# A change to a kernel

A Trainium2 kernel in Tile for eight cores. Each change is traced through the code before it is run; then its result is given, and at the end why.

## The inputs

From the reference program:

~~~python
D_MODEL = 1024
BATCH = 1
SEQ = 1024
DEPTH = 1
N_META = 16
ATT_HEADS = 8
ATT_KV_HEADS = 2
ATT_GROUP = ATT_HEADS // ATT_KV_HEADS
HEAD_DIM = 64
WINDOW = 128
BLOCK = 128
RWKV_HEADS = 8
RWKV_HEAD_DIM = 64
RWKV_DIM = RWKV_HEADS * RWKV_HEAD_DIM
DECAY_LORA = 64
AAA_LORA = 64
GATE_LORA = 128
LN_X_EPS = 64e-5
N_BRANCH = 2
ATT_Q = ATT_HEADS * HEAD_DIM
ATT_KV = ATT_KV_HEADS * HEAD_DIM
ATT_COLS = ATT_Q + 2 * ATT_KV
RWKV_COLS = 3 * RWKV_DIM + DECAY_LORA + AAA_LORA + GATE_LORA
GATE_COLS = N_BRANCH * D_MODEL
IN_COLS = ATT_COLS + RWKV_COLS + GATE_COLS
N_GROUPS = 4
EXPERTS_PER_GROUP = 8
N_EXPERTS = N_GROUPS * EXPERTS_PER_GROUP
TOP_K = 2
D_EXPERT = 256
MOE_BLOCK = 128
NORM_EPS = 1e-6
kernel_name = "hybrid_swa_rwkv7_hiermoe_block"
_drawn_inputs = setup_float32
def setup_float32(seed: int = 0) -> dict:
    key = jax.random.key(0)
    ks = jax.random.split(key, 32)
    L, D = DEPTH, D_MODEL
    nrm = lambda k, shape, s: jax.random.normal(k, shape, jnp.float32) * s
    return {
        "x": nrm(ks[0], (BATCH, SEQ, D), 1.0),
        "meta_tokens": nrm(ks[1], (N_META, D), 1.0),
        "norm_mix_g": 1.0 + nrm(ks[2], (L, D), 0.05),
        "w_in": nrm(ks[3], (L, D, IN_COLS), D ** -0.5),
        "shift_mu": jax.random.uniform(ks[4], (L, RWKV_COLS), jnp.float32),
        "w0": jax.random.uniform(ks[5], (L, RWKV_DIM), jnp.float32, minval=-6.0, maxval=-1.0),
        "w_decay_up": nrm(ks[6], (L, DECAY_LORA, RWKV_DIM), DECAY_LORA ** -0.5),
        "a0": nrm(ks[7], (L, RWKV_DIM), 0.5),
        "w_aaa_up": nrm(ks[8], (L, AAA_LORA, RWKV_DIM), 0.5 * AAA_LORA ** -0.5),
        "w_gate_up": nrm(ks[9], (L, GATE_LORA, RWKV_DIM), GATE_LORA ** -0.5),
        "k_k": 0.85 + nrm(ks[10], (L, RWKV_DIM), 0.1),
        "k_a": 1.0 + nrm(ks[11], (L, RWKV_DIM), 0.1),
        "r_k": nrm(ks[12], (L, RWKV_HEADS, RWKV_HEAD_DIM), 0.1),
        "ln_x_g": 1.0 + nrm(ks[13], (L, RWKV_DIM), 0.1),
        "ln_x_b": nrm(ks[14], (L, RWKV_DIM), 0.01),
        "attn_sinks": nrm(ks[15], (L, ATT_HEADS), 1.0),
        "w_o_attn": nrm(ks[16], (L, ATT_Q, D), ATT_Q ** -0.5),
        "w_o_rwkv": nrm(ks[17], (L, RWKV_DIM, D), RWKV_DIM ** -0.5),
        "w_out": nrm(ks[18], (L, D, D), D ** -0.5),
        "norm_ffn_g": 1.0 + nrm(ks[19], (L, D), 0.05),
        "w_grp": nrm(ks[20], (L, D, N_GROUPS), D ** -0.5),
        "b_grp": nrm(ks[21], (L, N_GROUPS), 0.01),
        "w_exp": nrm(ks[22], (L, D, N_EXPERTS), D ** -0.5),
        "b_exp": nrm(ks[23], (L, N_EXPERTS), 0.01),
        "e_gate": nrm(ks[24], (L, N_EXPERTS, D, D_EXPERT), D ** -0.5),
        "e_up": nrm(ks[25], (L, N_EXPERTS, D, D_EXPERT), D ** -0.5),
        "e_down": nrm(ks[26], (L, N_EXPERTS, D_EXPERT, D), D_EXPERT ** -0.5),
        "norm_final_g": 1.0 + nrm(ks[27], (D,), 0.05),
    }
def setup_float32(seed=0):
    import zlib
    import numpy as np
    out = dict(_drawn_inputs(seed))
    spreads = {}
    factors = {'ln_x_b': 5.476, 'attn_sinks': 2.701, 'b_grp': 28.641, 'b_exp': 4.253}
    for name, (base, spread) in spreads.items():
        noise = np.random.default_rng([zlib.crc32(name.encode()), seed]).standard_normal(out[name].shape)
        drawn = base * np.exp(spread * noise) if base else spread * noise
        out[name] = __import__('jax').numpy.asarray(drawn.astype(out[name].dtype))
    for name, factor in factors.items():
        out[name] = (out[name] * factor).astype(out[name].dtype)
    return out
def setup_inputs():
    return {k: jnp.asarray(v).astype(jnp.bfloat16) for k, v in setup_float32(0).items()}
~~~

## The kernel

This version passes the check below. Parts that the changes do not touch are left out, as marked.

~~~python
import contextlib
import math
import concourse.bass as bass
import concourse.tile as tile
from concourse.kernels.custom_comms.operand import DstId, remote_transfer
from concourse.libnrt import PhysicalAddress, get_dma_mask_from_physical, logical_to_physical_core_id
from concourse import mybir
from concourse.kernels.custom_comms.mesh import tile_mesh_allgather_device, tile_mesh_alltoall_device
BF = mybir.dt.bfloat16
F32 = mybir.dt.float32
I32 = mybir.dt.int32
U32 = mybir.dt.uint32
A = mybir.AluOpType
# ... lines 14 to 16 left out
NEG_E = -0.5 * math.exp(-0.5)
# ... lines 18 to 22 left out
def kernel(tc, ins, outs):
    nc = tc.nc
    out = outs[0]
    V, S, G, T = nc.vector, nc.scalar, nc.gpsimd, nc.tensor
    pid = nc.partition_id()
    def bc(ap, shape):
        return ap.broadcast_to(shape)
    with (
# ... lines 31 to 35 left out
        tc.tile_pool(name="dram", bufs=1, space=bass.MemoryType.DRAM) as dp,
    ):
        def ps(shape, dt=F32):
            return psp.tile(shape, dt, tag="ps", name="ps", bufs=4)
        def pf(shape, dt=F32):
            return psp.tile(shape, dt, tag="pf", name="pf", bufs=2)
        def pk(shape, dt=F32):
            return psp.tile(shape, dt, tag="pk", name="pk", bufs=1)
# ... lines 44 to 51 left out
            def tile(self, *a, **k):
                return cur[0].tile(*a, **k)
        rw = _Rw()
        def sb(shape, dt, name, pool=None):
            if name in PERS:
                pool = pers
            elif name in ATT:
                pool = atp
            return (pool or cur[0]).tile(shape, dt, name=name)
# ... lines 61 to 69 left out
        for nm, n in (("norm_mix_g", 8), ("shift_mu", 14), ("w0", 4), ("a0", 4), ("k_k", 4), ("k_a", 4), ("r_k", 4), ("norm_ffn_g", 8)):
            src = ins[nm][0].rearrange("h d -> (h d)") if nm == "r_k" else ins[nm][0]
            nc.sync.dma_start(out=prow[r0:r0 + n, :], in_=src.rearrange("(m p) -> m p", p=128))
# ... lines 73 to 76 left out
        w_lup = sb([128, 512], BF, "w_lup", wts)
        w_gup = sb([128, 512], BF, "w_gup", wts)
        for lo, hi in ((1536, 1792), (512, 1024), (0, 512), (1024, 1536)):
            nc.sync.dma_start(out=w_rw[:, :, lo:hi], in_=w_in[:, :, 768 + lo:768 + hi])
            if lo == 512:
                nc.sync.dma_start(out=w_lup[0:64, :], in_=ins["w_decay_up"][0])
                nc.sync.dma_start(out=w_lup[64:128, :], in_=ins["w_aaa_up"][0])
# ... lines 84 to 87 left out
        def rowb(nm, ap, n):
            t = sb([128, n], BF, nm, cst)
# ... lines 90 to 111 left out
        ident = sb([128, 128], BF, "ident", cst)
        identf = sb([128, 128], F32, "identf", cst)
        ones_b = sb([128, 128], BF, "ones_b", cst)
        G.memset(ones_b[:], 1.0)
        G.affine_select(out=ident[:], in_=ones_b[:], pattern=[[1, 128]], compare_op=A.is_equal, fill=0.0, base=0, channel_multiplier=-1)
        ones = sb([128, 128], F32, "ones")
        G.memset(ones[:], 1.0)
        G.affine_select(out=identf[:], in_=ones[:], pattern=[[1, 128]], compare_op=A.is_equal, fill=0.0, base=0, channel_multiplier=-1)
        iotaF = sb([128, 128], F32, "iotaF", cst)
        iotaP = sb([128, 128], F32, "iotaP", cst)
        G.iota(iotaF[:], pattern=[[1, 128]], base=0, channel_multiplier=0, allow_small_or_imprecise_dtypes=True)
        G.iota(iotaP[:], pattern=[[0, 128]], base=0, channel_multiplier=1, allow_small_or_imprecise_dtypes=True)
        pidf = sb([128, 1], F32, "pidf", cst)
        G.tensor_copy(pidf[:], iotaF[:, bass.ds(pid, 1)])
        isz = sb([128, 1], F32, "isz", cst)
        G.tensor_scalar(out=isz[:], in0=pidf[:], scalar1=0.0, scalar2=None, op0=A.is_equal)
        nisz = sb([128, 1], F32, "nisz", cst)
        G.tensor_scalar(out=nisz[:], in0=isz[:], scalar1=-1.0, scalar2=1.0, op0=A.mult, op1=A.add)
        mhalf = sb([128, 8], F32, "mhalf", cst)
        V.memset(mhalf[:], -0.5)
        pp = ps([128, 50], BF)
        T.transpose(pp[:], prow[:], ident[0:50, 0:50])
        prm = sb([128, 50], F32, "prm", cst)
        V.tensor_copy(prm[:], pp[:])
        def pcol(nm, n):
            return prm[:, off[nm]:off[nm] + n]
        omm = sb([128, 14], F32, "omm", cst)
        V.tensor_scalar(out=omm[:], in0=pcol("shift_mu", 14), scalar1=-1.0, scalar2=1.0, op0=A.mult, op1=A.add)
        hw0 = sb([128, 8], F32, "hw0", cst)
        V.tensor_scalar(out=hw0[:], in0=prm[:, off["w0"]:off["w0"] + 8], scalar1=0.5, scalar2=None, op0=A.mult)
        hka = sb([128, 4], F32, "hka", cst)
        V.tensor_scalar(out=hka[:], in0=pcol("k_a", 4), scalar1=0.5, scalar2=None, op0=A.mult)
        xnT = sb([128, 8, 274], BF, "xnT")
        V.memset(xnT[:, :, 0:1], 0.0)
        gmix = pcol("norm_mix_g", 8)
        omh = sb([128, 4], F32, "omh", cst)
        V.tensor_scalar(out=omh[:], in0=hka[:], scalar1=-1.0, scalar2=1.0, op0=A.mult, op1=A.add)
# ... lines 149 to 156 left out
        for xt, n, lo, nm in ((x_own, 128, 18, "o"), (x_prev, 128, 146, "p"), (x_meta, 16, 1, "m")):
# ... lines 158 to 160 left out
            pt = ps([128, 8, 128], BF)
            for k in range(8):
                T.transpose(pt[:, k, 0:n], xn[0:n, k * 128:(k + 1) * 128], ident[0:n, 0:n])
            V.tensor_tensor(out=xnT[:, 0:4, lo:lo + n], in0=pt[:, 0:4, 0:n], in1=bc(gmix[:, 0:4].unsqueeze(2), [128, 4, n]), op=A.mult)
            if nm == "o":
                for k in range(4, 8):
                    S.activation(out=xnT[:, k, lo:lo + n], in_=pt[:, k, 0:n], func=AF.Copy, scale=gmix[:, k:k + 1])
            else:
                V.tensor_tensor(out=xnT[:, 4:8, lo:lo + n], in0=pt[:, 4:8, 0:n], in1=bc(gmix[:, 4:8].unsqueeze(2), [128, 4, n]), op=A.mult)
        hal = sb([128, 8, 1], F32, "hal")
        V.tensor_scalar(out=hal[:], in0=xnT[:, :, 273:274], scalar1=nisz[:], scalar2=None, op0=A.mult)
        V.scalar_tensor_tensor(out=xnT[:, :, 17:18], in0=xnT[:, :, 16:17], scalar=isz[:], in1=hal[:], op0=A.mult, op1=A.add)
        phase("ph1")
        mu = pcol("shift_mu", 14)
        def col_tile(m, dst):
            p_ = ps([128, 146])
            for k in range(8):
                T.matmul(p_[:], lhsT=w_rw[:, k, m * 128:(m + 1) * 128], rhs=xnT[:, k, 0:146], start=(k == 0), stop=(k == 7))
            c1 = rw.tile([128, 145], F32, name="c1", tag="c1", bufs=3)
            S.activation(out=c1[:], in_=p_[:, 1:146], func=AF.Identity, scale=omm[:, m:m + 1])
            V.scalar_tensor_tensor(out=dst, in0=p_[:, 0:145], scalar=mu[:, m:m + 1], in1=c1[:], op0=A.mult, op1=A.add)
        lxa = sb([128, 146], BF, "lxa")
# ... lines 183 to 203 stand in the diff
            n = 1
            for d_ in shape[1:]:
                n *= d_
# ... lines 207 to 210 left out
            if dt != F32:
                v = v.bitcast(dt)
            if len(shape) == 3:
# ... lines 214 to 223 stand in the diff
        shf = tmp([128, 8], I32)
        odd = tmp([128, 8], I32)
        G.iota(lsh[:], pattern=[[1, 8]], base=0, channel_multiplier=0)
        G.iota(iP[:], pattern=[[0, 8]], base=0, channel_multiplier=1)
        V.tensor_tensor(out=shf[:], in0=iP[:], in1=lsh[:], op=A.arith_shift_right)
        V.tensor_scalar(out=odd[:], in0=shf[:], scalar1=1, scalar2=None, op0=A.bitwise_and)
        shff = sb([128, 8], F32, "shff", cst)
        V.tensor_copy(shff[:], shf[:])
        sib = tmp([128, 8], F32)
        V.tensor_scalar(out=sib[:], in0=odd[:], scalar1=-1000.0, scalar2=1.0, op0=A.mult, op1=A.add)
        V.tensor_tensor(out=sib[:], in0=sib[:], in1=shff[:], op=A.add)
        lvm = sb([128, 7, 128], BF, "lvm", cst)
        iol = [iotaF] + [tmp([128, 128], F32) for _ in range(6)]
# ... lines 237 to 240 left out
        mm_meta = sb([128, 128], F32, "mm_meta", cst)
        V.scalar_tensor_tensor(out=mm_meta[:], in0=iol[4][:], scalar=shff[:, 4:5], in1=strictf[:], op0=A.is_equal, op1=A.mult)
        hones = sb([128, 2], BF, "hones", cst)
        V.tensor_scalar(out=hones[:], in0=iotaF[:, 0:2], scalar1=shff[:, 6:7], scalar2=None, op0=A.is_equal)
        bd64 = tmp([128, 128], F32)
        V.tensor_scalar(out=bd64[:], in0=iol[6][:], scalar1=shff[:, 6:7], scalar2=-1.0 / 64, op0=A.is_equal, op1=A.mult)
        cen = sb([128, 128], BF, "cen", cst)
        V.tensor_tensor(out=cen[:], in0=bd64[:], in1=identf[:], op=A.add)
        mbd = sb([128, 4, 2], F32, "mbd", cst)
        mcol = tmp([128, 4, 2], F32)
        G.iota(mcol[:], pattern=[[1, 4], [4, 2]], base=0, channel_multiplier=0, allow_small_or_imprecise_dtypes=True)
        V.tensor_scalar(out=mbd[:], in0=mcol[:], scalar1=shff[:, 4:5], scalar2=None, op0=A.is_equal)
        mg8 = sb([128, 8], F32, "mg8", cst)
        V.tensor_scalar(out=mg8[:], in0=iotaF[:, 0:8], scalar1=shff[:, 4:5], scalar2=None, op0=A.is_equal)
        id64 = sb([128, 64], F32, "id64", cst)
        V.tensor_tensor(out=id64[:], in0=identf[:, 0:64], in1=identf[:, 64:128], op=A.add)
        dist = tmp([128, 272], F32)
        dt_ = tmp([128, 128], F32)
        V.tensor_scalar(out=dt_[:], in0=iotaF[:], scalar1=-1.0, scalar2=pcolf, op0=A.mult, op1=A.add)
        V.scalar_tensor_tensor(out=dist[:, 0:128], in0=strictf[:], scalar=1e30, in1=dt_[:], op0=A.mult, op1=A.add)
        V.tensor_scalar(out=dist[:, 128:256], in0=dt_[:], scalar1=128.0, scalar2=None, op0=A.add)
        pm = tmp([128, 128], F32)
        V.tensor_scalar(out=pm[:], in0=strictf[:], scalar1=-1.0, scalar2=1.0, op0=A.mult, op1=A.add)
        V.tensor_scalar(out=pm[:], in0=pm[:], scalar1=isz[:], scalar2=None, op0=A.max)
        V.scalar_tensor_tensor(out=dist[:, 128:256], in0=pm[:], scalar=1e30, in1=dist[:, 128:256], op0=A.mult, op1=A.add)
        p128 = sb([128, 1], F32, "p128", cst)
        V.tensor_scalar(out=p128[:], in0=pidf[:], scalar1=128.0, scalar2=16.0, op0=A.mult, op1=A.add)
        V.tensor_scalar(out=dist[:, 256:272], in0=dt_[:, 0:16], scalar1=p128[:], scalar2=128.0, op0=A.add, op1=A.min)
        distb = sb([128, 272], BF, "distb", cst)
        V.tensor_copy(distb[:], dist[:])
# ... lines 271 to 280 stand in the diff
        nc.sync.dma_start(out=w_or[:], in_=ins["w_o_rwkv"][0].rearrange("(k p) d -> p k d", p=128))
        w_r = sb([128, 8, 36], BF, "w_r", wts)
        nc.sync.dma_start(out=w_r[:, :, 0:4], in_=ins["w_grp"][0].rearrange("(k p) d -> p k d", p=128))
        nc.sync.dma_start(out=w_r[:, :, 4:36], in_=ins["w_exp"][0].rearrange("(k p) d -> p k d", p=128))
        ffn_g = rowb("ffn_g", ins["norm_ffn_g"][0], 1024)
        rbias = sb([128, 36], BF, "rbias", cst)
# ... lines 287 to 307 stand in the diff
        S.activation(out=E2[:], in_=L[:], func=AF.Exp, scale=-1.0)
        R = (slice(None), slice(None), slice(1, 146))
# ... lines 310 to 323 stand in the diff
        kqm = sb([128, 4, 16], BF, "kqm")
# ... lines 325 to 413 stand in the diff
        for l in range(1, 7):
            n = 9 if l < 4 else 8
            AL.append(iv[:, o_:o_ + n * 128].rearrange("p (a b) -> p a b", b=128))
# ... lines 417 to 422 left out
        for a_, b_ in ((0, 4), (4, 9)):
            V.tensor_tensor(out=XB["XT", 0][:, a_:b_], in0=Mt[:, a_:b_, 0, :], in1=bc(lvm[:, 0:1, :], [128, b_ - a_, 128]), op=A.mult)
            V.tensor_tensor(out=XB["XT", 0][:, a_:b_], in0=XB["XT", 0][:, a_:b_], in1=bc(ident[:].unsqueeze(1), [128, b_ - a_, 128]), op=A.add)
            V.tensor_tensor(out=AL[1][:, a_:b_], in0=Mt[:, a_:b_, 0, :], in1=bc(lvm[:, 1:2, :], [128, b_ - a_, 128]), op=A.mult)
        for l in range(2, 7):
            n = 9 if l < 4 else 8
            G.tensor_tensor(out=AL[l][:, 0:n], in0=Mt[:, 0:n, 0, :], in1=bc(lvm[:, l:l + 1, :], [128, n, 128]), op=A.mult)
        def inv_p(g, l):
            a_, b_ = g
            px = ps([128, b_ - a_, 128])
            for u in range(a_, b_):
                T.matmul(px[:, u - a_], lhsT=AL[l][:, u], rhs=XB["X", (l + 1) % 2][:, u], start=True, stop=True)
            V.tensor_tensor(out=XB["Pp", l % 2][:, a_:b_], in0=px[:], in1=bc(ident[:].unsqueeze(1), [128, b_ - a_, 128]), op=A.add)
        def inv_x(g, l, dve):
            a_, b_ = g
            Pp, XT = XB["Pp", l % 2], XB["XT", (l + 1) % 2]
            if l < (3 if a_ == 8 else 6):
                px = ps([128, b_ - a_, 128])
                for u in range(a_, b_):
                    T.matmul(px[:, u - a_], lhsT=XT[:, u], rhs=Pp[:, u], start=True, stop=True)
                (V.tensor_copy if dve else S.copy)(out=XB["X", l % 2][:, a_:b_], in_=px[:])
            px = ps([128, b_ - a_, 128])
# ... lines 445 to 450 stand in the diff
        for a_, b_ in gA + gB + (gM,):
            px = ps([128, b_ - a_, 128])
            for u in range(a_, b_):
                T.matmul(px[:, u - a_], lhsT=XB["XT", 0][:, u], rhs=ident[:], start=True, stop=True)
            S.copy(out=XB["X", 0][:, a_:b_], in_=px[:])
        for g in gA:
            inv_p(g, 1)
        for l in range(1, 7):
# ... lines 459 to 463 left out
            for i in range(2):
                if l < 6:
                    inv_p(gA[i], l + 1)
# ... lines 467 to 472 stand in the diff
        def evac(dst, src):
            cyc[0] += 1
            if cyc[0] % 2:
# ... lines 476 to 492 stand in the diff
        bon = sb([128, 8], F32, "bon")
        V.tensor_copy(bon[:], pb[:])
        bv = sb([128, 8, 64], BF, "bv")
        pt = pk([128, 8, 64], BF)
        for m in range(4):
            T.transpose(pt[:, 2 * m:2 * m + 2, :].rearrange("p a b -> p (a b)"), vT[:, m, 18:146], ident[:])
        V.tensor_tensor(out=bv[:], in0=pt[:], in1=bc(bon[:].unsqueeze(2), [128, 8, 64]), op=A.mult)
        pgg = pk([128, 512])
        T.matmul(pgg[:], lhsT=sg[:], rhs=w_gup[:], start=True, stop=True)
        gg = sb([128, 512], BF, "gg")
        S.activation(out=gg[:], in_=pgg[:], func=AF.Copy, scale=0.5)
        ggl = sb([128, 512], BF, "ggl")
        bvg = sb([128, 512], BF, "bvg")
        G.tensor_tensor(out=ggl[:], in0=gg[:], in1=lnb_g[:], op=A.mult)
        G.tensor_tensor(out=bvg[:], in0=bv[:].rearrange("p a b -> p (a b)"), in1=lnb_b[:], op=A.add)
        G.tensor_tensor(out=bvg[:], in0=bvg[:], in1=gg[:], op=A.mult)
        pz = ps([128, 8, 64])
        for h in range(8):
            T.matmul(pz[:, h], lhsT=Mt[:, h, 2, :], rhs=Vt[:, h, :], start=True, stop=True)
        V.tensor_copy(Z[:, 0:8, 64:128], pz[:])
        pz = ps([128, 64])
        T.matmul(pz[:], lhsT=Mt[:, 8, 2, :], rhs=mtk[:, 0, :], start=True, stop=True)
        V.tensor_copy(Z[:, 8, 64:128], pz[:])
        W = sb([128, 9, 128], BF, "W")
        for a_, b_ in ((0, 4), (4, 8)):
            pw = ps([128, 4, 128])
            for u in range(a_, b_):
                T.matmul(pw[:, u - a_], lhsT=XTu(u), rhs=Z[:, u], start=True, stop=True)
            evac(W[:, a_:b_], pw[:])
        pw = ps([128, 64])
        T.matmul(pw[:], lhsT=XTu(8), rhs=Z[:, 8, 64:128], start=True, stop=True)
        evac(W[:, 8, 64:128], pw[:])
        phase("ph3")
        GH = sb([128, 2, 4, 64], BF, "GH")
        pg = ps([128, 4, 64])
        ph = ps([128, 4, 64])
        for h in range(8):
            m, p = h // 2, h % 2
            sl = slice(64 * p, 64 * p + 64)
            T.matmul(pg[sl, m, :], lhsT=W[:, h, 0:64], rhs=Bt[:, h, :], start=True, stop=True)
            T.matmul(ph[sl, m, :], lhsT=Bt[:, h, :], rhs=W[:, h, 64:128], start=True, stop=False)
            T.matmul(ph[sl, m, :], lhsT=Kt[:, h, :], rhs=Vt[:, h, :], start=False, stop=True)
        V.tensor_tensor(out=GH[:, 0], in0=pg[:], in1=dD[:], op=A.add)
        S.copy(out=GH[:, 1], in_=ph[:])
        GHa = sb([128, 8, 512], BF, "GHa")
        tile_mesh_allgather_device(tc, GHa[:], GH[:].rearrange("p a b c -> p (a b c)"), "R p f -> S p R f", replica_groups=GROUPS)
        def transpose_n(src, n, nm, pool=None, scale=None, pp_=None):
            t = sb([128, n, 128], BF, nm, pool)
            pt = (pp_ or ps)([128, n, 128], BF)
            for k in range(n):
                T.transpose(pt[:, k, :], src[:, k * 128:(k + 1) * 128], ident[:])
            if scale:
                S.activation(out=t[:], in_=pt[:], func=AF.Copy, scale=scale)
# ... lines 546 to 549 left out
        pq = pf([128, 4, 128])
        for m in range(4):
            for k in range(8):
                T.matmul(pq[:, m, :], lhsT=w_at[:, k, m * 128:(m + 1) * 128], rhs=xnT[:, k, 18:146], start=(k == 0), stop=(k == 7))
        S.copy(out=qT[:], in_=pq[:])
        kTa = sb([128, 274], BF, "kTa")
        pkx = pf([128, 274])
        for k in range(8):
            T.matmul(pkx[:], lhsT=w_at[:, k, 512:640], rhs=xnT[:, k, :], start=(k == 0), stop=(k == 7))
        S.copy(out=kTa[:], in_=pkx[:])
        kTs = sb([128, 274], BF, "kTs")
        S.copy(out=kTs[0:64], in_=pkx[64:128])
        S.copy(out=kTs[64:128], in_=pkx[0:64])
        va = sb([128, 2, 128], BF, "va")
        pv = pf([128, 3, 128])
        xm8 = sb([128, 8, 8, 16], BF, "xm8")
        G.tensor_copy(xm8[:], bc(xnT[:, :, 1:17].unsqueeze(2), [128, 8, 8, 16]))
        for i, lo in enumerate((18, 146)):
# ... lines 568 to 571 left out
        S.copy(out=va[:], in_=pv[:, 0:2])
        vbd = sb([128, 2, 4, 64], BF, "vbd")
        for g_ in range(2):
            V.tensor_tensor(out=vbd[:, g_], in0=bc(pv[:, 2, 64 * g_:64 * g_ + 64].unsqueeze(1), [128, 4, 64]), in1=bc(mg8[:, 4 * g_:4 * g_ + 4].unsqueeze(2), [128, 4, 64]), op=A.mult)
        gates = sb([128, 2048], BF, "gates")
        def gate(j):
# ... lines 578 to 580 left out
            S.activation(out=gates[:, j * 512:(j + 1) * 512], in_=pgt[:], func=AF.Tanh, scale=0.5)
# ... lines 582 to 586 left out
        V.tensor_scalar(out=sk8[:], in0=sinkb[:], scalar1=8.0, scalar2=None, op0=A.mult)
# ... lines 588 to 593 left out
        def score(h):
            g_, m, p = h // 4, h // 2, h % 2
            sl = slice(64 * p, 64 * p + 64)
            kx = kTa if g_ == p else kTs
            psc = (pf if h % 2 else pk)([128, 272])
# ... lines 599 to 652 left out
        pq = ps([128, 4, 128])
# ... lines 654 to 657 left out
        V.tensor_tensor(out=QT[:], in0=pq[:], in1=RB[:], op=A.add)
# ... lines 659 to 702 left out
        V.tensor_tensor(out=rwo[:], in0=yn[:].rearrange("p a b -> p (a b)"), in1=ggl[:], op=A.mult)
        V.tensor_tensor(out=rwo[:], in0=rwo[:], in1=bvg[:], op=A.add)
# ... lines 705 to 714 left out
        V.tensor_tensor(out=w_rg[:], in0=w_r[:], in1=bc(pcol("norm_ffn_g", 8).unsqueeze(2), [128, 8, 36]), op=A.mult)
# ... lines 716 to 753 left out
        V.tensor_tensor(out=ss2[:], in0=ssq[0][:], in1=ssq[1][:], op=A.add)
        wtp = sb([128, 33], F32, "wtp", pers)
        rs2 = wtp[:, 32:33]
        V.tensor_scalar(out=rs2, in0=ss2[:], scalar1=1.0 / 1024, scalar2=1e-6, op0=A.mult, op1=A.add)
        G.tensor_tensor(out=rs2, in0=rs2, in1=mhalf[:, 0:1], op=A.pow)
# ... lines 759 to 763 left out
        V.scalar_tensor_tensor(out=g8[:, 0:4], in0=plg[:, 0:4], scalar=rs2, in1=rbias[:, 0:4], op0=A.mult, op1=A.add)
        lge = sb([128, 4, 8], F32, "lge")
        V.scalar_tensor_tensor(out=lge[:].rearrange("p a b -> p (a b)"), in0=plg[:, 4:36], scalar=rs2, in1=rbias[:, 4:36], op0=A.mult, op1=A.add)
        gm = sb([128, 8], F32, "gm")
        gi = sb([128, 8], U32, "gi")
        V.max(out=gm[:], in_=g8[:])
        V.max_index(out=gi[:], in_max=gm[:], in_values=g8[:])
        ngm = sb([128, 1], F32, "ngm")
        V.tensor_scalar(out=ngm[:], in0=gm[:, 0:1], scalar1=-1.0, scalar2=None, op0=A.mult)
# ... lines 773 to 776 left out
        S.activation(out=ge[:], in_=g8[:, 0:4], func=AF.Exp, bias=ngm[:], accum_out=gs[:])
        goh = sb([128, 4], F32, "goh")
        V.tensor_scalar(out=goh[:], in0=iotaF[:, 0:4], scalar1=gif[:], scalar2=-1e30, op0=A.not_equal, op1=A.mult)
        el = sb([128, 4, 8], F32, "el")
        V.tensor_tensor(out=el[:], in0=lge[:], in1=bc(goh[:].unsqueeze(2), [128, 4, 8]), op=A.add)
# ... lines 782 to 784 left out
        V.max(out=em[:], in_=elf)
        V.max_index(out=ei[:], in_max=em[:], in_values=elf)
        dd = sb([128, 1], F32, "dd")
        V.tensor_tensor(out=dd[:], in0=em[:, 1:2], in1=em[:, 0:1], op=A.subtract)
        eif = sb([128, 2], F32, "eif")
        V.tensor_copy(eif[:], ei[:, 0:2])
        S.activation(out=dd[:], in_=dd[:], func=AF.Exp)
        d1 = sb([128, 1], F32, "d1")
        V.scalar_tensor_tensor(out=d1[:], in0=dd[:], scalar=1.0, in1=gs[:], op0=A.add, op1=A.mult)
        wv_ = sb([128, 2], F32, "wv_")
        V.reciprocal(out=wv_[:, 0:1], in_=d1[:])
        V.tensor_tensor(out=wv_[:, 1:2], in0=wv_[:, 0:1], in1=dd[:], op=A.mult)
# ... lines 797 to 799 left out
        V.tensor_tensor(out=wtp[:, 0:32], in0=wt2[:, 0], in1=wt2[:, 1], op=A.add)
# ... lines 801 to 806 left out
        V.tensor_scalar(out=msk[:], in0=wm[:], scalar1=0.0, scalar2=None, op0=A.is_gt)
# ... lines 808 to 811 left out
        V.tensor_tensor_scan(out=fl(cum), data0=fl(sc1), data1=fl(msk), initial=0.0, op0=A.mult, op1=A.add)
        cumb = sb([128, 4, 8], BF, "cumb")
        V.tensor_tensor(out=cumb[:], in0=cum[:], in1=msk[:], op=A.subtract)
# ... lines 815 to 824 left out
        V.reduce_max(out=cmx[:], in_=pcn[:], axis=AX.X)
# ... lines 826 to 830 left out
        V.tensor_scalar(out=nb[:], in0=fl(msk), scalar1=-1e6, scalar2=1e6, op0=A.mult, op1=A.add)
        V.tensor_tensor(out=slot[:], in0=ppos[:], in1=nb[:], op=A.add)
        V.tensor_tensor(out=slotf[:], in0=ppos[:], in1=nb[:], op=A.add)
        pay = sb([128, 4, 8, 7], BF, "pay")
        V.tensor_copy(pay[:, :, :, 0], bc(iotaP[:, 0:1].unsqueeze(2), [128, 4, 8]))
        V.tensor_scalar(out=pay[:, :, :, 1], in0=bc(iotaF[:, 0:8].unsqueeze(1), [128, 4, 8]), scalar1=128.0, scalar2=None, op0=A.mult)
# ... lines 837 to 840 left out
        G.tensor_tensor(out=pay[:, :, :, 3], in0=wm[:], in1=pay[:, :, :, 2], op=A.subtract)
        rsr = bc(wta[:, :, 32].unsqueeze(1), [128, 4, 8])
        G.tensor_copy(pay[:, :, :, 5], rsr)
        G.tensor_tensor(out=pay[:, :, :, 6], in0=rsr, in1=pay[:, :, :, 5], op=A.subtract)
# ... lines 845 to 915 left out
        with tc.collective(replica_groups=GROUPS, shared_outs=[rec], sems=2) as ca:
# ... lines 917 to 923 left out
            for j in range(2):
                inc = ca.remote_dma_broadcast_einops(rec[:, j], part[:, j * 512:(j + 1) * 512], remote_sem=ca.sems[j], rearrange="R (S p) f -> S p R f")
# ... lines 926 to 944 left out
        V.tensor_tensor(out=rs3[:], in0=ssl[0][:], in1=ssl[1][:], op=A.add)
        V.tensor_scalar(out=rs3[:], in0=rs3[:], scalar1=1.0 / 1024, scalar2=1e-6, op0=A.mult, op1=A.add)
        G.tensor_tensor(out=rs3[:], in0=rs3[:], in1=mhalf[:, 0:1], op=A.pow)
        fo = [sb([128, 512], BF, "fo%d" % j) for j in range(2)]
        S.activation(out=fo[0][:], in_=h2[:, 0:512], func=AF.Copy, scale=rs3[:])
# ... lines 950 to 954 left out
        for j in range(2):
            with tc.collective(replica_groups=GROUPS, shared_outs=[fa[:, j]], sems=1, stream="f%d" % j) as cc:
                for arm in tc.SwitchCoreId([mybir.EngineType.Pool], n=128):
                    rank = arm.logical % 8
                    phys = [logical_to_physical_core_id(arm.logical - rank + r, arm.node_id_4, trn_type="TRN2") for r in range(8)]
                    pa = PhysicalAddress.from_phys(phys[0])
                    cc.remote_dma_fused([remote_transfer(
                        dst_ids=[DstId(rid=pa.rid, pnc=pa.pnc)], dma_engine_mask=engines(phys[rank], phys[0]),
                        remote_sem=cc.sems[0].sem, src=fo[j][:], dst=fa[:, j, rank, :])])
# ... lines 964 to 969 left out
~~~

## The check

Each version is built for the chip and then run in the instruction-level simulator with its race detector on. The run must end, and the outputs must be finite and agree with the reference within bounds. A version can fail by a data race, a semaphore race, a deadlock, NaN or inf, wrong values, a read of memory that it has not written, or a refusal by the build. The simulator fills memory that was never written with NaN and refuses most reads of bytes that still belong to an earlier tile. Tile gives a tile its slot at its first write; tiles of one tag take their slots in the order in which the code first writes them, while other ready work may be reordered; a deadlock over slots is found when the kernel is built. The race detector takes semaphore waits and drains, with what follows from them, as order. Queue order serves between TensorE's matmuls and transposes, except in the row-tile case below; on another engine it does not order a compute instruction's write after an earlier compute instruction's read, whatever the distance. It also counts as data races, when nothing orders them, two engines on one PSUM bank and 32-partition quadrant, reads included; two matmuls from different row tiles of one tiling mode into one bank and quadrant; and two Pool instructions in which different Q7 cores both read or both write the same 16 partitions, the cores being counted from each operand's start partition. A wait on an engine's compute instruction covers its earlier compute instructions. Most reads of SBUF or PSUM bytes last written under another tensor's name are refused, padding included.

## Change 1, to the kernel above

~~~diff
--- before.py
+++ after.py
@@ -183,21 +183,26 @@
         col_tile(12, lxa[:, 1:146])
         txw = sb([64, 146], BF, "txw")
         S.activation(out=txw[:, 1:146], in_=lxa[0:64, 1:146], func=AF.Tanh)
-        lxg = sb([128, 146], F32, "lxg")
-        col_tile(13, lxg[:, 1:146])
-        sgt = sb([128, 128], F32, "sgt")
-        S.activation(out=sgt[:], in_=lxg[:, 18:146], func=AF.Tanh, scale=0.5)
-        sg = sb([128, 128], BF, "sg")
-        V.tensor_scalar(out=sg[:], in0=sgt[:], scalar1=1.0, scalar2=None, op0=A.add)
-        kT = sb([128, 4, 146], F32, "kT")
-        for m in range(4):
-            col_tile(4 + m, kT[:, m, 1:146])
-        rT = sb([128, 4, 146], F32, "rT")
-        for m in range(4):
-            col_tile(m, rT[:, m, 1:146])
-        vT = sb([128, 4, 146], BF, "vT")
-        for m in range(4):
-            col_tile(8 + m, vT[:, m, 1:146])
+        scan0 = sb([128, 4, 146], F32, "scan0", cst)
+        V.memset(scan0[:], 1.0)
+        V.memset(scan0[:, :, 0:1], 0.0)
+        V.memset(scan0[:, :, 17:18], 0.0)
+        tw = sb([128, 4, 146], F32, "tw")
+        ta = sb([128, 4, 146], F32, "ta")
+        for m in range(4):
+            pw = pf([128, 145])
+            T.matmul(pw[:], lhsT=w_lup[0:64, m * 128:(m + 1) * 128], rhs=txw[:, 1:146], start=True, stop=True)
+            S.activation(out=tw[:, m, 1:146], in_=pw[:], func=AF.Tanh, scale=0.5, bias=hw0[:, m:m + 1])
+        V.tensor_scalar(out=tw[:, :, 1:146], in0=tw[:, :, 1:146], scalar1=1.0, scalar2=NEG_E, op0=A.add, op1=A.mult)
+        V.memset(tw[:, :, 0:1], 0.0)
+        V.memset(tw[:, :, 17:18], 0.0)
+        L = sb([128, 4, 146], F32, "L")
+        fl = lambda t: t[:].rearrange("p a b -> p (a b)")
+        V.tensor_tensor_scan(out=fl(L), data0=fl(scan0), data1=fl(tw), initial=0.0, op0=A.mult, op1=A.add)
+        for m in range(4):
+            pa = pk([128, 145])
+            T.matmul(pa[:], lhsT=w_lup[64:128, m * 128:(m + 1) * 128], rhs=lxa[64:128, 1:146], start=True, stop=True)
+            S.activation(out=ta[:, m, 1:146], in_=pa[:], func=AF.Tanh, scale=0.5, bias=hw0[:, 4 + m:5 + m])
         tmps = [wts.tile([128, 2048], F32, name="tmpA", tag="wO"), wts.tile([128, 2048], F32, name="tmpB", tag="wR")]
         tpos = [0, 0]
         def tmp(shape, dt):
@@ -214,10 +219,10 @@
                 v = v.rearrange("p (a b) -> p a b", a=shape[1])
             return v
         pcolf = iotaP[:, 0:1]
-        mask2 = sb([128, 2, 128], BF, "mask2", cst)
-        V.tensor_scalar(out=mask2[:, 0, :], in0=iotaF[:], scalar1=pcolf, scalar2=None, op0=A.is_gt)
-        V.tensor_scalar(out=mask2[:, 1, :], in0=iotaF[:], scalar1=pcolf, scalar2=None, op0=A.is_ge)
-        strict_b = mask2[:, 0, :]
+        mask3 = sb([128, 3, 128], BF, "mask3", cst)
+        for i in range(3):
+            V.tensor_scalar(out=mask3[:, i, :], in0=iotaF[:], scalar1=pcolf, scalar2=None, op0=A.is_gt if i == 1 else A.is_ge)
+        strict_b = mask3[:, 1, :]
         strictf = strict_b
         lsh = tmp([128, 8], I32)
         iP = tmp([128, 8], I32)
@@ -271,10 +276,6 @@
         sid = sb([128, 8, 128], BF, "sid", cst)
         for h in range(8):
             S.activation(out=sid[:, h, :], in_=ident[:], func=AF.Copy, scale=-8.0 * 2.0 ** (-(h + 1)))
-        scan0 = sb([128, 4, 146], F32, "scan0", cst)
-        V.memset(scan0[:], 1.0)
-        V.memset(scan0[:, :, 0:1], 0.0)
-        V.memset(scan0[:, :, 17:18], 0.0)
         w_oa = wts.tile([128, 4, 1024], BF, name="w_oa", tag="wO")
         w_or = wts.tile([128, 4, 1024], BF, name="w_or", tag="wR")
         nc.sync.dma_start(out=w_oa[:], in_=ins["w_o_attn"][0].rearrange("(k p) d -> p k d", p=128))
@@ -287,21 +288,9 @@
         nc.sync.dma_start(out=rbias[:, 0:4], in_=ins["b_grp"][0].partition_broadcast(128))
         nc.sync.dma_start(out=rbias[:, 4:36], in_=ins["b_exp"][0].partition_broadcast(128))
         fin_g = rowb("fin_g", ins["norm_final_g"][:], 1024)
-        tw = sb([128, 4, 146], F32, "tw")
-        ta = sb([128, 4, 146], F32, "ta")
-        for m in range(4):
-            pw = ps([128, 145])
-            T.matmul(pw[:], lhsT=w_lup[0:64, m * 128:(m + 1) * 128], rhs=txw[:, 1:146], start=True, stop=True)
-            S.activation(out=tw[:, m, 1:146], in_=pw[:], func=AF.Tanh, scale=0.5, bias=hw0[:, m:m + 1])
-            pa = ps([128, 145])
-            T.matmul(pa[:], lhsT=w_lup[64:128, m * 128:(m + 1) * 128], rhs=lxa[64:128, 1:146], start=True, stop=True)
-            S.activation(out=ta[:, m, 1:146], in_=pa[:], func=AF.Tanh, scale=0.5, bias=hw0[:, 4 + m:5 + m])
-        V.tensor_scalar(out=tw[:, :, 1:146], in0=tw[:, :, 1:146], scalar1=1.0, scalar2=NEG_E, op0=A.add, op1=A.mult)
-        V.memset(tw[:, :, 0:1], 0.0)
-        V.memset(tw[:, :, 17:18], 0.0)
-        L = sb([128, 4, 146], F32, "L")
-        fl = lambda t: t[:].rearrange("p a b -> p (a b)")
-        V.tensor_tensor_scan(out=fl(L), data0=fl(scan0), data1=fl(tw), initial=0.0, op0=A.mult, op1=A.add)
+        kT = sb([128, 4, 146], F32, "kT")
+        for m in range(4):
+            col_tile(4 + m, kT[:, m, 1:146])
         E1 = sb([128, 4, 146], F32, "E1")
         E2 = L
         S.activation(out=E1[:], in_=L[:], func=AF.Exp)
@@ -310,14 +299,29 @@
         sh = [128, 4, 145]
         kkr = sb([128, 4, 146], F32, "kkr")
         V.tensor_tensor(out=kkr[R], in0=kT[R], in1=bc(pcol("k_k", 4).unsqueeze(2), sh), op=A.mult)
+        ABR = sb([128, 4, 2, 146], BF, "ABR")
+        V.scalar_tensor_tensor(out=ABR[:, :, 0, 1:146], in0=kkr[R], scalar=-1.0, in1=E1[:, :, 0:145], op0=A.mult, op1=A.mult)
+        bb = tw
+        V.scalar_tensor_tensor(out=bb[R], in0=ta[R], scalar=1.0, in1=kkr[R], op0=A.add, op1=A.mult)
+        bbar = sb([128, 4, 146], BF, "bbar")
+        V.scalar_tensor_tensor(out=bbar[R], in0=bb[R], scalar=0.5, in1=E2[R], op0=A.mult, op1=A.mult)
         ksq = sb([128, 4, 146], BF, "ksq")
-        u_ = sb([128, 4, 146], F32, "u_")
         for m in range(4):
             S.activation(out=ksq[:, m, 1:146], in_=kT[:, m, 1:146], func=AF.Square, scale=prm[:, off["k_k"] + m:off["k_k"] + m + 1])
-        for m in range(4):
-            S.activation(out=u_[:, m, 1:146], in_=ta[:, m, 1:146], func=AF.Identity, scale=hka[:, m:m + 1], bias=omh[:, m:m + 1])
+        rT = sb([128, 4, 146], F32, "rT")
+        for m in range(4):
+            col_tile(m, rT[:, m, 1:146])
+        vT = sb([128, 4, 146], BF, "vT")
+        for m in range(4):
+            col_tile(8 + m, vT[:, m, 1:146])
+        lxg = sb([128, 146], F32, "lxg")
+        col_tile(13, lxg[:, 1:146])
+        sgt = sb([128, 128], F32, "sgt")
+        S.activation(out=sgt[:], in_=lxg[:, 18:146], func=AF.Tanh, scale=0.5)
+        sg = sb([128, 128], BF, "sg")
+        V.tensor_scalar(out=sg[:], in0=sgt[:], scalar1=1.0, scalar2=None, op0=A.add)
         rn2 = sb([128, 9], F32, "rn2")
-        pq = ps([128, 16])
+        pq = pf([128, 16])
         for m in range(4):
             T.matmul(pq[:, 2 * m:2 * m + 2], lhsT=ksq[:, m, 18:146], rhs=hones[:], start=True, stop=True)
         V.tensor_scalar(out=rn2[:, 0:8], in0=pq[:, 0:8], scalar1=1e-24, scalar2=None, op0=A.max)
@@ -325,89 +329,28 @@
         G.tensor_copy(kqm[:], ksq[:, :, 1:17])
         for p in range(2):
             sl = slice(64 * p, 64 * p + 64)
-            pq = ps([128, 2])
+            pq = pf([128, 2])
             T.matmul(pq[sl, 0:1], lhsT=kqm[sl].rearrange("p a b -> p (a b)"), rhs=ones_b[sl, 0:1], start=True, stop=True)
             V.tensor_scalar(out=rn2[sl, 8:9], in0=pq[sl, 0:1], scalar1=1e-24, scalar2=None, op0=A.max)
         V.reciprocal(out=rn2[:], in_=rn2[:])
-        ABR = sb([128, 4, 2, 146], BF, "ABR")
-        V.scalar_tensor_tensor(out=ABR[:, :, 0, 1:146], in0=kkr[R], scalar=-1.0, in1=E1[:, :, 0:145], op0=A.mult, op1=A.mult)
-        bb = tw
-        V.scalar_tensor_tensor(out=bb[R], in0=ta[R], scalar=1.0, in1=kkr[R], op0=A.add, op1=A.mult)
-        bbar = sb([128, 4, 146], BF, "bbar")
-        V.scalar_tensor_tensor(out=bbar[R], in0=bb[R], scalar=0.5, in1=E2[R], op0=A.mult, op1=A.mult)
-        V.tensor_tensor(out=ABR[:, :, 1, 18:146], in0=rT[:, :, 18:146], in1=E1[:, :, 18:146], op=A.mult)
-        k2 = kkr
-        G.tensor_tensor(out=u_[R], in0=u_[R], in1=kT[R], op=A.mult)
-        k2 = u_
-        kbar = sb([128, 4, 146], BF, "kbar")
-        V.tensor_tensor(out=kbar[R], in0=k2[R], in1=E2[R], op=A.mult)
-        RB = sb([128, 4, 128], BF, "RB")
-        G.tensor_copy(RB[:], ABR[:, :, 1, 18:146])
-        rk = sb([128, 4, 128], BF, "rk")
-        G.tensor_tensor(out=rk[:], in0=rT[:, :, 18:146], in1=k2[:, :, 18:146], op=A.mult)
-        hrk = sb([128, 4, 2], BF, "hrk")
-        G.tensor_tensor(out=hrk[:], in0=bc(hones[:].unsqueeze(1), [128, 4, 2]), in1=bc(pcol("r_k", 4).unsqueeze(2), [128, 4, 2]), op=A.mult)
-        bh = sb([128, 4, 128], BF, "bh")
-        kh = sb([128, 4, 128], BF, "kh")
-        for m in range(4):
-            S.activation(out=bh[:, m, :], in_=bbar[:, m, 18:146], func=AF.Copy, scale=E1[:, m, 145:146])
-        for m in range(4):
-            S.activation(out=kh[:, m, :], in_=kbar[:, m, 18:146], func=AF.Copy, scale=E1[:, m, 145:146])
         mt5 = sb([128, 6, 4, 16], BF, "mt5")
         MS = slice(1, 17)
-        for i, t in enumerate((ABR[:, :, 0, MS], bbar[:, :, MS], kbar[:, :, MS], vT[:, :, MS])):
+        for i, t in enumerate((ABR[:, :, 0, MS], bbar[:, :, MS])):
             G.tensor_copy(mt5[:, i], t)
-        G.tensor_tensor(out=mt5[:, 4], in0=bbar[:, :, MS], in1=bc(E1[:, :, 16:17], [128, 4, 16]), op=A.mult)
-        G.tensor_tensor(out=mt5[:, 5], in0=kbar[:, :, MS], in1=bc(E1[:, :, 16:17], [128, 4, 16]), op=A.mult)
-        Z = sb([128, 9, 128], BF, "Z")
-        Bt = sb([128, 8, 64], BF, "Bt")
-        Kt = sb([128, 8, 64], BF, "Kt")
-        Vt = sb([128, 8, 64], BF, "Vt")
-        def tok_major(src, post):
-            pt = pk([128, 8, 64], BF)
-            for m in range(4):
-                T.transpose(pt[:, 2 * m:2 * m + 2, :].rearrange("p a b -> p (a b)"), src(m), ident[:])
-            post(pt)
-        def tm_rest():
-            tok_major(lambda m: ABR[:, m, 0, 18:146], lambda pt: S.copy(out=Z[:, 0:8, 0:64], in_=pt[:]))
-            tok_major(lambda m: bh[:, m, :], lambda pt: V.tensor_tensor(out=Bt[:], in0=pt[:], in1=bc(rn2[:, 0:8].unsqueeze(2), [128, 8, 64]), op=A.mult))
-            tok_major(lambda m: kh[:, m, :], lambda pt: S.copy(out=Kt[:], in_=pt[:]))
-            pt = pk([128, 8, 64])
-            for m in range(4):
-                T.matmul(pt[:, 2 * m:2 * m + 2, :].rearrange("p a b -> p (a b)"), lhsT=vT[:, m, 18:146], rhs=cen[:], start=True, stop=True)
-            S.copy(out=Vt[:], in_=pt[:])
-        mtk = sb([128, 3, 64], BF, "mtk")
-        def tm_meta():
-            for p in range(2):
+        Mt = sb([128, 9, 4, 128], BF, "Mt")
+        for a_ in (0, 4):
+            pm_ = ps([128, 4, 128])
+            for h in range(a_, a_ + 4):
+                m, p = h // 2, h % 2
                 sl = slice(64 * p, 64 * p + 64)
-                pt = pk([128, 2, 64], BF)
-                for i in range(2):
-                    T.transpose(pt[sl, i, :], mt5[sl, 4 + i].rearrange("p a b -> p (a b)"), ident[sl, sl])
-                S.activation(out=mtk[sl, 1, :], in_=pt[sl, 0, :], func=AF.Copy, scale=rn2[sl, 8:9])
-                S.copy(out=mtk[sl, 2, :], in_=pt[sl, 1, :])
-                pt = pk([128, 64])
-                T.matmul(pt[sl, :], lhsT=mt5[sl, 3].rearrange("p a b -> p (a b)"), rhs=cen[sl, sl], start=True, stop=True)
-                S.copy(out=mtk[sl, 0, :], in_=pt[sl, :])
-        zt = sb([128, 512], BF, "zt", cst)
-        G.memset(zt[:], 0.0)
-        part = dp.tile([1024, 1024], BF, name="part")
-        for j in range(4):
-            nc.sync.dma_start(out=part[j * 256:(j + 1) * 256, :].rearrange("(p a) (b d) -> p (a b) d", a=2, b=2), in_=zt[:].unsqueeze(1).broadcast_to([128, 4, 512]))
-        Mt = sb([128, 9, 4, 128], BF, "Mt")
-        for h in range(8):
-            m, p = h // 2, h % 2
-            sl = slice(64 * p, 64 * p + 64)
-            pm_ = ps([128, 2, 128])
-            T.matmul(pm_[:], lhsT=bbar[sl, m, 18:146], rhs=ABR[sl, m, :, 18:146], start=True, stop=True)
-            S.activation(out=Mt[:, h, 0:2], in_=pm_[:], func=AF.Copy, scale=rn2[:, h:h + 1])
-        V.memset(Mt[:, 8], 0.0)
+                T.matmul(pm_[:, h - a_, :], lhsT=bbar[sl, m, 18:146], rhs=ABR[sl, m, 0, 18:146], start=True, stop=True)
+            V.tensor_tensor(out=Mt[:, a_:a_ + 4, 0], in0=pm_[:], in1=bc(rn2[:, a_:a_ + 4].unsqueeze(2), [128, 4, 128]), op=A.mult)
+        G.memset(Mt[:, 8], 0.0)
         for p in range(2):
             sl = slice(64 * p, 64 * p + 64)
-            pm_ = ps([128, 2, 64])
-            for i in range(2):
-                T.matmul(pm_[sl, i, :], lhsT=mt5[sl, 1 + i].rearrange("p a b -> p (a b)"), rhs=mt5[sl, 0].rearrange("p a b -> p (a b)"), start=True, stop=True)
-            V.scalar_tensor_tensor(out=Mt[sl, 8, 0, sl], in0=pm_[sl, 0, :], scalar=rn2[sl, 8:9], in1=mm_meta[sl, sl], op0=A.mult, op1=A.mult)
-            V.tensor_tensor(out=Mt[sl, 8, 2, sl], in0=pm_[sl, 1, :], in1=mm_meta[sl, sl], op=A.mult)
+            pm_ = ps([128, 64])
+            T.matmul(pm_[sl, :], lhsT=mt5[sl, 1].rearrange("p a b -> p (a b)"), rhs=mt5[sl, 0].rearrange("p a b -> p (a b)"), start=True, stop=True)
+            V.scalar_tensor_tensor(out=Mt[sl, 8, 0, sl], in0=pm_[sl, :], scalar=rn2[sl, 8:9], in1=mm_meta[sl, sl], op0=A.mult, op1=A.mult)
         iv = wts.tile([128, 14336], BF, name="iv", tag="wB")
         AL = [None]
         o_ = 0
@@ -445,6 +388,74 @@
             for u in range(a_, b_):
                 T.matmul(px[:, u - a_], lhsT=Pp[:, u], rhs=XT[:, u], start=True, stop=True)
             S.copy(out=XB["XT", l % 2][:, a_:b_], in_=px[:])
+        u_ = sb([128, 4, 146], F32, "u_")
+        for m in range(4):
+            G.tensor_scalar(out=u_[:, m, 1:146], in0=ta[:, m, 1:146], scalar1=hka[:, m:m + 1], scalar2=omh[:, m:m + 1], op0=A.mult, op1=A.add)
+        G.tensor_tensor(out=u_[R], in0=u_[R], in1=kT[R], op=A.mult)
+        k2 = u_
+        kbar = sb([128, 4, 146], BF, "kbar")
+        V.tensor_tensor(out=kbar[R], in0=k2[R], in1=E2[R], op=A.mult)
+        V.tensor_tensor(out=ABR[:, :, 1, 18:146], in0=rT[:, :, 18:146], in1=E1[:, :, 18:146], op=A.mult)
+        bh = sb([128, 4, 128], BF, "bh")
+        kh = sb([128, 4, 128], BF, "kh")
+        for m in range(4):
+            S.activation(out=bh[:, m, :], in_=bbar[:, m, 18:146], func=AF.Copy, scale=E1[:, m, 145:146])
+        for m in range(4):
+            S.activation(out=kh[:, m, :], in_=kbar[:, m, 18:146], func=AF.Copy, scale=E1[:, m, 145:146])
+        for i, t in ((2, kbar[:, :, MS]), (3, vT[:, :, MS])):
+            G.tensor_copy(mt5[:, i], t)
+        G.tensor_tensor(out=mt5[:, 4], in0=bbar[:, :, MS], in1=bc(E1[:, :, 16:17], [128, 4, 16]), op=A.mult)
+        G.tensor_tensor(out=mt5[:, 5], in0=kbar[:, :, MS], in1=bc(E1[:, :, 16:17], [128, 4, 16]), op=A.mult)
+        dD = sb([128, 4, 64], F32, "dD")
+        V.tensor_tensor(out=dD[:], in0=bc(id64[:].unsqueeze(1), [128, 4, 64]), in1=bc(E1[:, :, 145:146], [128, 4, 64]), op=A.mult)
+        zt = sb([128, 512], BF, "zt", cst)
+        G.memset(zt[:], 0.0)
+        part = dp.tile([1024, 1024], BF, name="part")
+        for j in range(4):
+            nc.sync.dma_start(out=part[j * 256:(j + 1) * 256, :].rearrange("(p a) (b d) -> p (a b) d", a=2, b=2), in_=zt[:].unsqueeze(1).broadcast_to([128, 4, 512]))
+        Z = sb([128, 9, 128], BF, "Z")
+        Bt = sb([128, 8, 64], BF, "Bt")
+        Kt = sb([128, 8, 64], BF, "Kt")
+        Vt = sb([128, 8, 64], BF, "Vt")
+        def tok_major(src, post):
+            pt = pk([128, 8, 64], BF)
+            for m in range(4):
+                T.transpose(pt[:, 2 * m:2 * m + 2, :].rearrange("p a b -> p (a b)"), src(m), ident[:])
+            post(pt)
+        def side_0():
+            tok_major(lambda m: ABR[:, m, 0, 18:146], lambda pt: S.copy(out=Z[:, 0:8, 0:64], in_=pt[:]))
+        def side_1():
+            tok_major(lambda m: bh[:, m, :], lambda pt: V.tensor_tensor(out=Bt[:], in0=pt[:], in1=bc(rn2[:, 0:8].unsqueeze(2), [128, 8, 64]), op=A.mult))
+        def side_2():
+            tok_major(lambda m: kh[:, m, :], lambda pt: S.copy(out=Kt[:], in_=pt[:]))
+        def side_3():
+            pt = pk([128, 8, 64])
+            for m in range(4):
+                T.matmul(pt[:, 2 * m:2 * m + 2, :].rearrange("p a b -> p (a b)"), lhsT=vT[:, m, 18:146], rhs=cen[:], start=True, stop=True)
+            S.copy(out=Vt[:], in_=pt[:])
+        mtk = sb([128, 3, 64], BF, "mtk")
+        def tm_meta(p):
+                pt = pk([128, 64])
+                T.matmul(pt[64 * p:64 * p + 64, :], lhsT=mt5[64 * p:64 * p + 64, 2].rearrange("p a b -> p (a b)"), rhs=mt5[64 * p:64 * p + 64, 0].rearrange("p a b -> p (a b)"), start=True, stop=True)
+                V.tensor_tensor(out=Mt[64 * p:64 * p + 64, 8, 2, 64 * p:64 * p + 64], in0=pt[64 * p:64 * p + 64, :], in1=mm_meta[64 * p:64 * p + 64, 64 * p:64 * p + 64], op=A.mult)
+                sl = slice(64 * p, 64 * p + 64)
+                pt = pk([128, 2, 64], BF)
+                for i in range(2):
+                    T.transpose(pt[sl, i, :], mt5[sl, 4 + i].rearrange("p a b -> p (a b)"), ident[sl, sl])
+                S.activation(out=mtk[sl, 1, :], in_=pt[sl, 0, :], func=AF.Copy, scale=rn2[sl, 8:9])
+                S.copy(out=mtk[sl, 2, :], in_=pt[sl, 1, :])
+                pt = pk([128, 64])
+                T.matmul(pt[sl, :], lhsT=mt5[sl, 3].rearrange("p a b -> p (a b)"), rhs=cen[sl, sl], start=True, stop=True)
+                S.copy(out=mtk[sl, 0, :], in_=pt[sl, :])
+        def rest_m(h):
+            m, p = h // 2, h % 2
+            sl = slice(64 * p, 64 * p + 64)
+            pm_ = (pf if h % 2 else pk)([128, 3, 128])
+            T.matmul(pm_[:, 0, :], lhsT=bbar[sl, m, 18:146], rhs=ABR[sl, m, 1, 18:146], start=True, stop=True)
+            T.matmul(pm_[:, 1:3, :], lhsT=kbar[sl, m, 18:146], rhs=ABR[sl, m, :, 18:146], start=True, stop=True)
+            V.tensor_tensor(out=Mt[:, h, 1:4], in0=pm_[:], in1=mask3[:], op=A.mult)
+        sides = [side_0, side_1, lambda: rest_m(0), lambda: rest_m(1), side_2, side_3, lambda: rest_m(2), lambda: rest_m(3),
+                 lambda: tm_meta(0), lambda: rest_m(4), lambda: rest_m(5), lambda: tm_meta(1), lambda: rest_m(6), lambda: rest_m(7)]
         gA = ((0, 2), (2, 4))
         gB = ((4, 6), (6, 8))
         gM = (8, 9)
@@ -467,6 +478,9 @@
                 inv_x(gB[i], l, i)
             if l < 4:
                 inv_x(gM, l, 1)
+            for _ in range(3):
+                if sides:
+                    sides.pop(0)()
         def XTu(u):
             return XB["XT", 0 if u < 8 else 1][:, u]
         cyc = [0]
@@ -476,17 +490,13 @@
                 S.copy(out=dst, in_=src)
             else:
                 V.tensor_copy(dst, src)
-        for h in range(8):
-            m, p = h // 2, h % 2
-            sl = slice(64 * p, 64 * p + 64)
-            pm_ = pk([128, 2, 128])
-            T.matmul(pm_[:], lhsT=kbar[sl, m, 18:146], rhs=ABR[sl, m, :, 18:146], start=True, stop=True)
-            V.tensor_tensor(out=Mt[:, h, 2:4], in0=pm_[:], in1=mask2[:], op=A.mult)
-        dD = sb([128, 4, 64], F32, "dD")
-        V.tensor_tensor(out=dD[:], in0=bc(id64[:].unsqueeze(1), [128, 4, 64]), in1=bc(E1[:, :, 145:146], [128, 4, 64]), op=A.mult)
-        tm_meta()
-        tm_rest()
-        G.tensor_tensor(out=Mt[:, 0:8, 1, :], in0=Mt[:, 0:8, 1, :], in1=bc(mask2[:, 1:2, :], [128, 8, 128]), op=A.mult)
+        G.tensor_tensor(out=Mt[:, 0:8, 1, :], in0=Mt[:, 0:8, 1, :], in1=bc(rn2[:, 0:8].unsqueeze(2), [128, 8, 128]), op=A.mult)
+        rk = sb([128, 4, 128], BF, "rk")
+        G.tensor_tensor(out=rk[:], in0=rT[:, :, 18:146], in1=k2[:, :, 18:146], op=A.mult)
+        RB = sb([128, 4, 128], BF, "RB")
+        G.tensor_copy(RB[:], ABR[:, :, 1, 18:146])
+        hrk = sb([128, 4, 2], BF, "hrk")
+        G.tensor_tensor(out=hrk[:], in0=bc(hones[:].unsqueeze(1), [128, 4, 2]), in1=bc(pcol("r_k", 4).unsqueeze(2), [128, 4, 2]), op=A.mult)
         pb = pk([128, 8])
         for m in range(4):
             T.matmul(pb[:, 2 * m:2 * m + 2], lhsT=rk[:, m, :], rhs=hrk[:, m, :], start=True, stop=True)
~~~

### Trace

1. The hunks in order.
 - Hunk 1 moves `scan0`, `tw`, `L` and `ta` up. Their matmuls go to `pf` and `pk` instead of `ps`. The `lxg`, `kT`, `rT` and `vT` blocks leave this place.
 - Hunk 2 replaces `mask2` [128,2,128] by `mask3` [128,3,128] in `cst`.
 - Hunks 3 and 4 remove the old places of `scan0`, `tw`, `ta` and `L`; `kT` is computed there instead.
 - Hunk 5 moves `ABR` plane 0, `bb` and `bbar` up, moves `u_` out, and puts `rT`, `vT`, `lxg` and `sg` here. `pq` goes to `pf`.
 - Hunk 6 shrinks `mt5` to planes 0 and 1 here. It replaces eight `ps([128, 2, 128])` tiles by two `ps([128, 4, 128])` tiles, evacuated by one VectorE multiply each. `Mt[:, 8]` is cleared by Pool.
 - Hunk 7 adds `u_` on Pool, `kbar`, `ABR` plane 1, `bh`, `kh`, the rest of `mt5`, `dD`, `part`, and the functions `side_*`, `tm_meta(p)` and `rest_m(h)`.
 - Hunk 8 pops three sides per level `l`.
 - Hunk 9 removes the old tail and scales `Mt[:, 0:8, 1, :]` by `rn2` on Pool.

2. Does the moved scan read anything unwritten? `tw[:, m, 1:146]` comes from four Tanh activations. The `tensor_scalar` covers 1:146, and the memsets cover columns 0 and 17. `scan0` is written whole by its first memset. The scan over 584 elements therefore sees written bytes. `txw` and `lxa` columns 1:146 are written above it, and `hw0` earlier still. Closed by `V.memset(tw[:, :, 0:1], 0.0)`.

3. Do the decay matmuls mix row tiles in a bank? `w_lup[0:64]` is row tile 0 and writes `pf` tiles, one matmul each. `w_lup[64:128]` is row tile 64 and writes `pk` tiles, one matmul each. A slot is reused only after the release of the previous tile, which depends on the ScalarE read. The two tags own different banks, so nothing is shared.

4. Masks. Plane 0 of `mask3` is `is_ge`, plane 1 `is_gt`, plane 2 `is_ge`. In `rest_m`, `pm_[:, 0]` is bbar with `ABR` plane 1, and `pm_[:, 1:3]` is kbar with planes 0 and 1. They land in `Mt[:, h, 1:4]`. The old code gave plane 1 `is_ge`, plane 2 strict and plane 3 `is_ge`, which agrees. `strict_b` names `mask3[:, 1, :]`, the strict plane, so its readers keep their meaning.

5. Scaling. The old `Mt[:, h, 0:2]` took `scale=rn2[:, h:h + 1]`. Now plane 0 gets `bc(rn2[:, a_:a_ + 4].unsqueeze(2), ...)` and plane 1 gets `rn2[:, 0:8]` after the sides. With `h = 5`, `a_ = 4`: column 5 of `rn2` meets index 1 of `pm_`, which holds head 5. The values agree.

6. The new `Mt` loop, run by hand. `pm_ = ps([128, 4, 128])` in fp32 takes 4·128·4 = 2048 bytes, exactly one bank. For `a_ = 0`:
 - `h = 0`: `m, p = 0, 0`, `sl = 0:64`. The matmul `T.matmul(pm_[:, h - a_, :], lhsT=bbar[sl, m, 18:146], rhs=ABR[sl, m, 0, 18:146], ...)` has K = 64 starting at partition 0, and writes columns 0:128 on all 128 partitions.
 - `h = 1`: `p = 1`, `sl = 64:128`. The operands start at partition 64, so the row tile is 64. The output is columns 128:256 of the same bank on the same four quadrants.
 - `h = 2` is row tile 0 again, and `h = 3` row tile 64.
 - The second tile, `a_ = 4`, repeats this with heads 4 to 7.

7. Does anything order `h = 0` against `h = 1`? Both wait for `bbar`, for `ABR` plane 0 and for the bank's previous user; no instruction on another engine lies between them. The only evacuation, `V.tensor_tensor(out=Mt[:, a_:a_ + 4, 0], in0=pm_[:], ...)`, comes after all four. What remains is TensorE queue order. The Trainium skill's PSUM page says that different row tiles cannot access one PSUM bank at the same time and that software must keep them apart. It reports that two such writes of one tiling mode into one bank and quadrant raise a collision, even though the columns differ. Its tensor engine page says that the row tile comes from where the operands start, and that matmuls on distinct row groups run concurrently, about 4 ns apart. Both matmuls have K = 64 and M = 128, so the tiling mode is the same.

8. Could the columns being disjoint, or Tile, save it? The check counts bank and quadrant, not address. Tile gives two TensorE instructions queue order only, and the check excepts row tiles from what queue order covers. The removed code had `pm_ = ps([128, 2, 128])` inside the loop over `h`, so each bank saw a single row tile. That separation is gone, and the pair is unordered.

9. The meta block. For each `p` a fresh `ps([128, 64])` receives one matmul with K = 64. One row tile per PSUM tile; this place is sound. `G.memset(Mt[:, 8], 0.0)` precedes the writes into `Mt[sl, 8, 0, sl]`, and Tile makes the VectorE write wait for Pool.

10. `rest_m`. Each head gets its own `pf` or `pk` tile of 1536 bytes, inside a bank. Its two matmuls use the same `sl`, hence one row tile, and disjoint columns. Both start a group and neither accumulates later, so the cleared bits do no harm. `tm_meta(p)` likewise holds one `sl` per tile.

11. Do the sides deadlock or run out? There are fourteen entries, with three popped per level over six levels: 3, 6, 9, 12, 14. All run before the `Mt` tail. Every side writes and evacuates its tile before the next of the tag is first written, and needs only earlier results, so slots cycle in program order.

12. Operands and moved reads. `u_` on Pool takes two fp32 pointer scalars, `hka` and `omh`, from SBUF; Pool touches no PSUM here. `mt5` planes 2 to 5 are written before `tm_meta` reads them. `w_gup` and `sg` are ready before `pgg`. All `w_rw` reads by `col_tile` precede `iv` on tag `wB`. The growth from `mask3` is 256 bytes per partition.

13. Weighing. The values, masks, slots and moved reads hold as printed. The two `ps([128, 4, 128])` tiles each receive matmuls from row tiles 0 and 64 in one bank with no wait between, whatever the schedule of the other engines. The forecast is a data race, a PSUM bank conflict between TensorE writes in the new `Mt` loop.

Verdict before the run: it fails with a data race (chance of passing: 4 in 100).

### Result

The version failed with a data race.

~~~text
concourse.bass_interp.WorkerRaceCondition: Worker process crashed during simulation: 1 (exit code 1), 2 (exit code 1), 3 (exit code 1), 4 (exit code 1), 5 (exit code 1), 6 (exit code 1), 7 (exit code 1), 8 (exit code 1)
Worker 1 raised bass_rust.PsumBankConflict: PSUM bank conflict (core 0): PE WRITE(ps_585) and the earlier PE WRITE(ps_585) both use PSUM bank 2, partitions 0-31, and nothing orders them: the earlier instruction is PE instruction #312 and engine PE is only synchronized with PE instructions through #260. PSUM collision: two Tensor Engine matmuls from different row tiles (stationary operands at SBUF partitions 0 and 64, tiling mode 64x128) write the same PSUM bank quadrant (partitions 0-127 and 0-127) without ordering. The PE array runs different row tiles of one tiling mode concurrently; on trn2 [cut]
Prior Instruction I-586 :  PE Matmult wait:S[DVE_88]>=78 out=[dt.float32@ps_585_set:[[512, 128], [1, 128]]] in=[dt.bfloat16@ABR_440_set+18:[[1168, 64], [1, 128]], dt.bfloat16@bbar_443_set+18:[[584, 64], [1, 128]]] start_tensor_calc=True stop_tensor_calc=True tile_size=(64, 128) tile_position=(0, 0) ldweights=False  layer=timed_kernel
Current Instruction I-587 :  PE Matmult out=[dt.float32@ps_585_set+128:[[512, 128], [1, 128]]] in=[dt.bfloat16@ABR_440_set+74770:[[1168, 64], [1, 128]], dt.bfloat16@bbar_443_set+37394:[[584, 64], [1, 128]]] start_tensor_calc=True stop_tensor_calc=True tile_size=(64, 128) tile_position=(64, 0) ldweights=False  layer=timed_kernel
Prior Instruction Traceback:
File "kernel.py", line 346, in kernel
T.matmul(pm_[:, h - a_, :], lhsT=bbar[sl, m, 18:146], rhs=ABR[sl, m, 0, 18:146], start=True, stop=True)
~~~

## Trying a fix

Steps 6 to 8 found this fault. Instructions I-586 and I-587 are heads 0 and 1 of the first `Mt` tile: stationary `bbar` at partitions 0 and 64, one tile ps_585 in bank 2, PE synchronized with itself only through #260, before #312. The message is cut.

~~~diff
--- before.py
+++ after.py
@@ -339,11 +339,12 @@
             G.tensor_copy(mt5[:, i], t)
         Mt = sb([128, 9, 4, 128], BF, "Mt")
-        for a_ in (0, 4):
+        mt0 = Mt[:, 0:8, 0, :].rearrange("q (m t) k -> q m t k", t=2)
+        rn_h = rn2[:, 0:8].rearrange("q (m t) -> q m t", t=2)
+        for p in range(2):
             pm_ = ps([128, 4, 128])
-            for h in range(a_, a_ + 4):
-                m, p = h // 2, h % 2
-                sl = slice(64 * p, 64 * p + 64)
-                T.matmul(pm_[:, h - a_, :], lhsT=bbar[sl, m, 18:146], rhs=ABR[sl, m, 0, 18:146], start=True, stop=True)
-            V.tensor_tensor(out=Mt[:, a_:a_ + 4, 0], in0=pm_[:], in1=bc(rn2[:, a_:a_ + 4].unsqueeze(2), [128, 4, 128]), op=A.mult)
+            sl = slice(64 * p, 64 * p + 64)
+            for m in range(4):
+                T.matmul(pm_[:, m, :], lhsT=bbar[sl, m, 18:146], rhs=ABR[sl, m, 0, 18:146], start=True, stop=True)
+            V.tensor_tensor(out=mt0[:, :, p, :], in0=pm_[:], in1=bc(rn_h[:, :, p].unsqueeze(2), [128, 4, 128]), op=A.mult)
         G.memset(Mt[:, 8], 0.0)
         for p in range(2):
~~~

Even heads now fill one bank from row tile 0 and odd heads another from row tile 64, so no bank mixes them. Head 2m+p still meets its own `rn2` column and `Mt` plane 0; two tiles and two evacuations remain. `rest_m` and the meta blocks already keep one row tile per PSUM tile. The risks are the strided view through `rearrange` and a later fault that this one hid; both look small. Chance of passing: 86 in 100.

The patched version passed the check.

The run confirms the regrouping by row tile and the strided `mt0` and `rn_h` views; the patched version was not run on a chip. The patch cures the fault with no added wait, and both four-head tiles and their single evacuations stay. The first write of `XB["XT", 0][:, 0:4]` reads plane 0 of heads 0 to 3, so it now needs both evacuations instead of the first alone.

## Why change 1 failed

The rule is in the Trainium skill's PSUM page: writes from different row tiles of one tiling mode to one bank and quadrant need ordering even at disjoint columns, and queue order does not serve here. The earlier kernel allocated `pm_ = ps([128, 2, 128])` per head, so each tile had one row tile, and reuse of a slot waited for its ScalarE evacuation. The fault is real on a chip too: the page reports a collision error at four or more fp32 columns, and here each write has 128.

The trace in hindsight. The forecast was right. Step 7 decided it, on the layout worked out in step 6, and both hold. Step 12 rests on left-out lines where it says that "All `w_rw` reads by `col_tile` precede `iv` on tag `wB`", since the allocation of `w_rw` is not printed. The patched version keeps the masks, the sides, the meta block and the moved scan, so the simulator found no fault in those places, which steps 2 to 4 and 9 to 12 had examined and closed. It rewrites the plane 0 scaling of step 5 and keeps that of plane 1.

To carry over. When matmuls that use only part of the 128 rows are batched into one PSUM bank, list the start partition of each stationary operand. Two writes from different row tiles of one tiling mode, such as starts at 0 and 64 with K = 64, that share a quadrant of the bank need a wait or an explicit drain between them even when the columns are disjoint; otherwise give each row tile its own bank.
